# A change to a kernel

A Trainium2 kernel in raw Bass. Each change is traced through the code before it is run; then its result is given, and at the end why.

## The inputs

From the reference program:

~~~python
D_MODEL = 1024
BATCH = 1
SEQ = 512
DEPTH = 1
HEAD_DIM = 64
ROPE_THETA = 10000.0
RMS_EPS = 1e-6
NEG_INF = -1e30
BLOCK = 128
A_Q_HEADS = 8
A_KV_HEADS = 2
A_GROUP = A_Q_HEADS // A_KV_HEADS
WINDOW = 128
A_Q_WIDTH = A_Q_HEADS * HEAD_DIM
A_KV_WIDTH = A_KV_HEADS * HEAD_DIM
HY_WIDTH = D_MODEL // 2
HY_ORDER = 2
HY_DIRS = 2
HY_SHORT = 3
HY_BANDS = 16
HY_POS_DIM = 1 + 2 * HY_BANDS
HY_FILTER_HIDDEN = 64
HY_DECAY_TARGET = 1e-2
HY_FAST_PCT = 0.3
HY_SLOW_PCT = 1.5
C_HEADS = 4
C_WIDTH = C_HEADS * 2 * HEAD_DIM
N_BRANCH = 3
IN_SIZES = (A_Q_WIDTH, A_KV_WIDTH, A_KV_WIDTH, (HY_ORDER + 1) * HY_WIDTH, C_WIDTH, C_WIDTH, C_WIDTH, N_BRANCH * D_MODEL)
IN_COLS = sum(IN_SIZES)
IN_SPLITS = tuple(sum(IN_SIZES[:i + 1]) for i in range(len(IN_SIZES) - 1))
D_FF = -(-8 * D_MODEL // (3 * 256)) * 256
N_HEADS = D_MODEL // HEAD_DIM
N_FOX_HEADS = N_HEADS // 2
N_SB_HEADS = N_HEADS - N_FOX_HEADS
FOX_WIDTH = N_FOX_HEADS * HEAD_DIM
SB_WIDTH = N_SB_HEADS * HEAD_DIM
def setup_inputs(seed=0):
    out = dict(first_inputs(seed))
    for name, value in second_inputs(seed + 1).items():
        if name != "x":
            out[name + "_2"] = value
    return out
def setup_inputs(seed=0):
    import zlib
    import numpy as np
    out = dict(_drawn_inputs(seed))
    spreads = {}
    factors = {'sink_a': 8.0,
     'qn_a': 8.0,
     'kn_a': 8.0,
     'lam_q2': 2.769,
     'conv_b_2': 5.77,
     'subln_c': 3.019,
     'conv_b': 2.951,
     'filt_f1': 2.914,
     'filt_f2': 3.016,
     'fox_out_g_2': 3.291,
     'sb_out_g_2': 3.264,
     'ffn_norm_g_2': 2.796}
    for name, (base, spread) in spreads.items():
        noise = np.random.default_rng([zlib.crc32(name.encode()), seed]).standard_normal(out[name].shape)
        drawn = base * np.exp(spread * noise) if base else spread * noise
        out[name] = jnp.asarray(drawn.astype(out[name].dtype))
    for name, factor in factors.items():
        out[name] = (out[name] * factor).astype(out[name].dtype)
    return out
~~~

## The kernel

This version passes the check below. Parts that the changes do not touch are left out, as marked.

~~~python
import math
import numpy as np
import concourse.bass as bass
from concourse import mybir
F32 = mybir.dt.float32
F32R = mybir.dt.float32r
ALU = mybir.AluOpType
ACT = mybir.ActivationFunctionType
AX = mybir.AxisListType
S = 512
D = 1024
NEG = -1e30
EPS = 1e-6
LAM0 = 0.2
RAW, HL, LA = 3, 3, 2
# ... lines 16 to 51 left out
        for _ in range(nk // 2):
# ... lines 53 to 77 left out
    def wait_ge(self, s, n):
        if n > self.had.get(id(s), 0):
            self.e.wait_ge(s, n)
            self.had[id(s)] = n
class Flow:
    def __init__(self):
        self.beside, self.deferred = [], []
# ... lines 85 to 98 left out
        for _ in range(n):
# ... lines 100 to 108 left out
    done, bank, n, turn = {}, {}, 0, 0
# ... lines 110 to 113 left out
        bank[name] = 4 * turn if two else 3 if name == "fl" else 0
# ... lines 115 to 119 left out
def build(nc, d, out):
    B0 = 16512
    VEC, NV = vec_layout()
    TABLE, OFFS, _ = slot_table()
    RUN, PLACE, ORDER = run_order(TABLE)
    DONE, BANK = counts(RUN)
    n_slots = len(OFFS)
    def sb(name, kb, shape, dt=F32):
        return nc.alloc_sbuf_tensor_at(name, shape, dt, offset=B0 + int(kb * 1024))
    def sem(name):
        return nc.alloc_semaphore(name)
    AR = 75
    hThi = sb("hThi", 0, [128, 8, S], F32R)
    hTlo = sb("hTlo", 16, [128, 8, S], F32R)
    wraw = [sb(f"wraw{i}", 32 + 4 * i, [128, 1024]) for i in range(RAW)]
    whi = [sb(f"whi{i}", 44 + 4 * i, [128, 1024], F32R) for i in range(HL)]
    wlo = [sb(f"wlo{i}", 56 + 4 * i, [128, 1024], F32R) for i in range(HL)]
# ... lines 137 to 141 left out
    ps = [nc.alloc_psum_tensor(f"ps{i}", [128, 512], F32) for i in range(8)]
    def col(name, i=0, n=1, p=128):
        o, _ = VEC[name]
        return vec[0:p, o + i:o + i + n]
# ... lines 146 to 182 left out
    va = sb("va", AR + 96, [128, 4, 128])
    T8 = [sb(f"T8_{i}", AR + (98, 99.5, 101, 0)[i], [128, 384]) for i in range(4)]
    PT = [sb(f"PT{i}", AR + (102.5, 104, 1.5, 3)[i], [128, 384]) for i in range(4)]
    maskA = sb("maskA", AR + 105.5, [128, 384])
    st = sb("st", AR + 107, [128, 128])
# ... lines 188 to 193 stand in the diff
    Pc = [sb(f"Pc{i}", AR + 72 + 2 * i, [128, 512]) for i in range(6)]
    oc = sb("oc", AR + 84, [128, 512])
    ocs = sb("ocs", AR + 86, [128, 512])
    PTc = [sb(f"PTc{i}", AR + 88 + 2 * i, [128, 512]) for i in range(3)]
    ochi = sb("ochi", AR + 0, [128, 4, S], F32R)
# ... lines 199 to 239 left out
    heads = lambda ap, n: ap.rearrange("p (h d) -> p h d", h=n)
    in_vec, in_z, in_w3, in_dec, in_tab, in_inv = (
        sem(n) for n in ("in_vec", "in_z", "in_w3", "in_dec", "in_tab", "in_inv"))
    in_x = [sem(f"in_x{i}") for i in range(4)]
    in_res, in_mask, in_late, out_done = (
        sem(n) for n in ("in_res", "in_mask", "in_late", "out_done"))
    raw_in = [sem(f"raw_in{i}") for i in range(RAW)]
    hi_done = [sem(f"hi_done{i}") for i in range(HL)]
    lo_done = [sem(f"lo_done{i}") for i in range(HL)]
    slot_read = [sem(f"slot_read{i}") for i in range(HL)]
    blocks = sem("blocks")
    n_sq, n_rs, n_row, n_tr, n_hi, n_lo = (sem(n) for n in ("n_sq", "n_rs", "n_row", "n_tr", "n_hi", "n_lo"))
    f_mlp, f_sin, f_h, f_ws, f_gen, f_td, f_sq, f_acc, f_dft, f_et, f_cc, f_nrm, f_nv, f_np, l_v, l_e = (
        sem(n) for n in ("f_mlp", "f_sin", "f_h", "f_ws", "f_gen", "f_td", "f_sq", "f_acc", "f_dft", "f_et", "f_cc",
                         "f_nrm", "f_nv", "f_np", "l_v", "l_e"))
    cv_a, cv_v, y_sp, y_sv, y_tr, y_tk, y_fw, y_fv, y_fp, y_z, y_iv, y_iz, ob_hi, ob_lo = (
        sem(n) for n in ("cv_a", "cv_v", "y_sp", "y_sv", "y_tr", "y_tk", "y_fw", "y_fv", "y_fp", "y_z", "y_iv", "y_iz",
                         "ob_hi", "ob_lo"))
# ... lines 258 to 265 stand in the diff
    xT_tr, xT_tc, e_x, e_hi, e_lo, p_acc, q_mm, r_row, u_g, u_sr = (
        sem(n) for n in ("xT_tr", "xT_tc", "e_x", "e_hi", "e_lo", "p_acc", "q_mm", "r_row", "u_g", "u_sr"))
    u_si, u_m, u_hi, u_lo, v_a, v_v = (
        sem(n) for n in ("u_si", "u_m", "u_hi", "u_lo", "v_a", "v_v"))
    qk_c, sv_c, fv_c, fl_v, fl_a, fl_d = (
        sem(n) for n in ("qk_c", "sv_c", "fv_c", "fl_v", "fl_a", "fl_d"))
    s_mk = sem("s_mk")
    s_qk, s_z, s_ab, s_ln, s_sc, s_sum, s_tr, s_ev, s_pv = (
        sem(n) for n in ("s_qk", "s_z", "s_ab", "s_ln", "s_sc", "s_sum", "s_tr", "s_ev", "s_pv"))
    x_qk, x_mx, x_ex, x_tr, x_ea, x_ev, x_pv, x_nv = (
# ... lines 276 to 284 stand in the diff
        for i in range(first, first + n_s):
            if i == first + n_s - 1:
                slot_end[i] = (blocks, DONE[nm] + (4 if mode == "tok" else cols // 128))
            else:
                own[i % HL] += 1
                slot_end[i] = (slot_read[i % HL], own[i % HL])
    def width(i):
        return OFFS[ORDER[i]][1]
    def slots(flow, name, rate, split):
        first, n_s, n, mode = PLACE[name]
        nb = 4 if mode == "tok" else n // 128
        for s in range(n_s):
            split(first + s + 1 + LA)
            for b in range(nb):
                yield s, b, s == n_s - 1
                if b < nb - 1:
                    flow.pump((b + 1) * rate // nb - b * rate // nb)
            flow.tick()
            flow.pump(rate - (nb - 1) * rate // nb)
    w_units = [(n, h) for n in range(4) for h in (0, 4, 1, 5, 2, 6, 3, 7)]
# ... lines 305 to 307 left out
    def span_a(n):
        k0, k1 = max(n - 1, 0), min(n + 1, 3)
        return k0, 128 * (k1 - k0 + 1), 0 if n > 0 else 128
    def score_bank(u):
        return 4 + u if u < 4 else u % 3
    def tensor_program(t):
        w, flow = Seen(t), Flow()
        free = [[] for _ in range(8)]
        nothing = lambda *_: None
        def take(b):
            for s, n in free[b]:
                w.wait_ge(s, n)
        def mm(o, l, r, first, last):
            return t.matmul(o, l, r, start=first, stop=last)
        def across(b, c, src):
            return t.transpose(ps[b][:, c * 128:(c + 1) * 128], src, ident)
        def group(name, act, ready, freed, rate=1, more=False, beside=None, last=True):
            first, n_s, n, mode = PLACE[name]
            for s, b, end in slots(flow, name, rate, nothing):
                i, bank = first + s, BANK[name] + b
                h = i % HL
                if b == 0:
                    w.wait_ge(lo_done[h], i // HL + 1)
                if s == 0 and not more:
                    take(bank)
                if s == 0 and beside:
                    beside(b, bank)
                for kk in range(2):
                    k = 2 * s + kk
                    ready(k, b)
                    ahi, alo = act(k)
                    if mode == "tok":
                        c0, c1 = kk * n, kk * n + n
                        rows = slice(b * 128, b * 128 + 128)
                        o = ps[bank][:, 0:n]
                        mm(o, ahi[:, rows], whi[h][:, c0:c1], s == 0 and kk == 0 and not (more or beside), False)
                        mm(o, ahi[:, rows], wlo[h][:, c0:c1], False, False)
                        op = mm(o, alo[:, rows], whi[h][:, c0:c1], False, last and end and kk == 1)
                    else:
                        c0 = kk * n + b * 128
                        o = ps[bank][:]
                        mm(o, whi[h][:, c0:c0 + 128], ahi, s == 0 and kk == 0 and not (more or beside), False)
                        mm(o, whi[h][:, c0:c0 + 128], alo, False, False)
                        op = mm(o, wlo[h][:, c0:c0 + 128], ahi, False, last and end and kk == 1)
                if end:
                    op.then_inc(blocks, 1)
                    reader = freed(b)
                    free[bank] = [reader] if reader else []
                elif b == (4 if mode == "tok" else n // 128) - 1:
                    op.then_inc(slot_read[h], 1)
# ... lines 358 to 391 left out
        def filters():
# ... lines 393 to 405 left out
            for o in range(2):
                w.wait_ge(f_ws, 3 * o + 3)
                for tt in range(4):
                    for j in range(2):
                        take(4 + j)
                        mm(ps[4 + j][:], h2[:, tt * 128:(tt + 1) * 128], w3[:, 2 * o + j, :], True, True).then_inc(f_gen, 1)
# ... lines 412 to 432 left out
        def hyena():
            for o in range(2):
# ... lines 435 to 457 left out
                for c in range(4):
# ... lines 459 to 466 left out
                    free[b] = [(y_iz, 5 * q + 4)]
                    yield
        def rotary(r, b, nj):
# ... lines 470 to 472 left out
            take(bank)
            for j in range(nj):
                op = across(bank, j, src[:, j * 128:(j + 1) * 128])
            op.then_inc(r_t, 1)
            free[bank] = [(r_e, q + 1)]
        def rotary_group(name, r, nj, rate=1):
# ... lines 479 to 481 left out
            group(name, hT, h_ready(0), freed, rate)
        def window():
            w.wait_ge(r_e, 8)
            def scores(u):
                n, h = w_units[u]
                k0, wd, _ = span_a(n)
                take(4)
                take(5)
                for i in range(2):
                    base = 64 * i
                    mm(ps[4 + i][:, 0:wd], qaT[base:base + 64, h, n * 128:(n + 1) * 128],
                       kaT[base:base + 64, 0, k0 * 128:k0 * 128 + wd], True, True).then_inc(a_qk, 1)
# ... lines 494 to 526 stand in the diff
            w.wait_ge(vc_c, 4)
            def scores(u):
                n, h = c_units[u]
                for c in range(2):
                    take(4 + c)
                    mm(ps[4 + c][:], qcT[64 * c:64 * c + 64, h, n * 128:(n + 1) * 128], kcT[64 * c:64 * c + 64, h, :],
                       True, True).then_inc(c_qk, 1)
                    free[4 + c] = [(c_ex, 2 * u + c + 1)]
            def turn(u):
                w.wait_ge(c_cb, 4 * u + 4)
                take(6)
                for k in range(4):
                    op = across(6, k, Pc[2 * (u % 3)][:, k * 128:(k + 1) * 128])
                op.then_inc(c_tr, 1)
                free[6] = [(c_ev, u + 1)]
            def values(u):
                n, h = c_units[u]
                w.wait_ge(c_ev, u + 1)
                if h == 0:
                    take(7)
                for k in range(4):
                    op = mm(ps[7][:, h * 128:(h + 1) * 128], PTc[u % 3][:, k * 128:(k + 1) * 128],
                            vc[:, k, h * 128:(h + 1) * 128], k == 0, k == 3)
                op.then_inc(c_pv, 1)
                if h == 3:
                    free[7] = [(c_oc, n + 1)]
            def out(n):
                w.wait_ge(c_rn, 4 * n + 4)
                take(6)
                for k in range(4):
                    op = across(6, k, ocs[:, k * 128:(k + 1) * 128])
                op.then_inc(c_ot, 1)
                free[6] = [(oc_lo, n + 1)]
# ... lines 560 to 579 left out
        def stick():
            w.wait_ge(qk_c, 8)
            def scores(u):
# ... lines 583 to 588 left out
                for i in range(2):
                    mm(ps[4 + i][:, n * 128:wd], identR[:], mkR[:], False, True).then_inc(s_qk, 1)
# ... lines 591 to 599 left out
            def values(u):
                n, h = s_units[u]
                w.wait_ge(s_ev, u + 1)
                w.wait_ge(sv_c, n + 1)
                if h == 0:
                    take(7)
                for k in range(n + 1):
                    op = mm(ps[7][:, h * 64:(h + 1) * 64], PT2[u % 2][:, k * 128:(k + 1) * 128], sv[:, k, h * 64:(h + 1) * 64],
                            k == 0, k == n)
                op.then_inc(s_pv, 1)
                if h == 7:
                    free[7] = [(o_c, u // 8 + 1)]
# ... lines 612 to 622 left out
        def fox():
            def scores(u):
# ... lines 625 to 633 left out
                for i in range(2):
                    b = score_bank(u + i)
                    mm(ps[b][:, n * 128:wd], identR[:], mkR[:], False, True).then_inc(x_qk, 1)
# ... lines 637 to 645 left out
            def values(u):
                n, h = pairs[u]
                b = 6 if n > 1 else 7
                w.wait_ge(x_ea if u % 2 else x_ev, u // 2 + 1)
                w.wait_ge(fv_c, 4)
                if h == 0:
                    take(b)
                for k in range(n + 1):
                    op = mm(ps[b][:, h * 64:(h + 1) * 64], PTf[u % 4][:, k * 128:(k + 1) * 128], fv[:, k, h * 64:(h + 1) * 64],
                            k == 0, k == n)
                op.then_inc(x_pv, 1)
                if h == 7:
                    free[b] = [(x_nv, 2 * (13, 15, 29, 31).index(u) + 2)]
# ... lines 659 to 674 left out
        flow.beside += [filters(), hyena()]
        for g in range(3):
            group("hy%d" % g, hT, h_ready(0), lambda b: (cv_v, 2 * (4 * g + b) + 2), 2)
        for half in range(2):
            group("gB%d" % half, hT, h_ready(0), lambda b: (g_t, 4 * half + b + 1), 2)
        flow.drain()
        def four_steps():
            for _ in range(4):
                yield
        flow.beside.append(four_steps())
# ... lines 685 to 687 left out
        for half in range(2):
            group("bB%d" % half, lambda k: (obhi[:, k, :], oblo[:, k, :]), lambda k, b: w.wait_ge(ob_lo, 4),
                  lambda b: (b_v, 4 * half + b + 1), 2)
        flow.beside.append(window())
        rotary_group("qc", 2, 4, 2)
        rotary_group("kc", 3, 4, 2)
        group("vc", hT, h_ready(0), lambda b: (vc_c, b + 1), 2)
        flow.flush()
        for half in range(2):
            group("gA%d" % half, hT, h_ready(0), lambda b: (g_t, 8 + 4 * half + b + 1), 2)
# ... lines 698 to 704 stand in the diff
        flow.drain()
        flow.beside.append(x_turned())
        for half in range(2):
            group("bC%d" % half, lambda k: (ochi[:, k, :], oclo[:, k, :]), lambda k, b: w.wait_ge(oc_lo, 4),
                  lambda b: (b_v, 16 + 4 * half + b + 1), 2)
# ... lines 710 to 722 left out
        flow.beside.append(stick())
        group("sv", hT, h_ready(2), lambda b: (sv_c, b + 1))
        flow.beside.append(fox())
# ... lines 726 to 728 left out
        fox_go.append(True)
        flow.drain()
        for half in range(2):
# ... lines 732 to 739 left out
        for half in range(2):
# ... lines 741 to 744 left out
            group("vd%d" % half, lambda k: (achi[:, k, :], aclo[:, k, :]), lambda k, b: w.wait_ge(u_lo, 22 + k + 1),
                  lambda b: None, beside=x_back)
    def vector_program(v):
        w, flow = Seen(v), Flow()
        state = [0]
# ... lines 750 to 760 stand in the diff
                if end:
                    evac(b, ps[BANK[name] + b], DONE[name] + b + 1)
        def scaled(i):
            w.wait_ge(n_rs, 3 * i + 3)
            v.tensor_scalar(x1[:, i, :], x1[:, i, :], small[:, 8 + i:9 + i], None, ALU.mult).then_inc(n_row, 1)
        def norm():
            for k in range(8):
                w.wait_ge(n_hi, k + 1)
                v.scalar_tensor_tensor(hTlo[:, k, :], ps[(4 + k) % 8][:], col("g1", k), hThi[:, k, :].bitcast(F32),
                                       ALU.mult, ALU.subtract).then_inc(n_lo, 1)
# ... lines 771 to 780 left out
        def sine(q, src, b, f):
# ... lines 782 to 784 left out
            v.tensor_scalar(ma[0][:], src, col(b, p=64), col(f, p=64), ALU.add, ALU.mult).then_inc(f_sin, 1)
# ... lines 786 to 788 left out
            v.tensor_scalar(ma[2][:], ma[1][:], MAGIC, None, ALU.subtract).then_inc(f_sin, 1)
# ... lines 790 to 795 left out
        def filters():
# ... lines 797 to 801 left out
            for o in range(2):
                f, b = w3[:, 2 * o, :], w3[:, 2 * o + 1, :]
                v.tensor_tensor(ma[0][:], f, b, ALU.add).then_inc(f_ws, 1)
                v.tensor_tensor(b, f, b, ALU.subtract).then_inc(f_ws, 1)
# ... lines 806 to 814 left out
            v.tensor_tensor(small[:, 41:42], small[:, 39:40], small[:, 38:39], ALU.subtract).then_inc(l_v, 1)
            w.wait_ge(l_v, 3)
            v.tensor_scalar(lam, small[:, 41:42], LAM0, None, ALU.subtract).then_inc(l_v, 1)
            yield
            w.wait_ge(in_dec, 16)
            for o in range(2):
# ... lines 821 to 828 left out
                for kt in range(2):
                    for j, dst in enumerate((Cre[o], Cim[o])):
# ... lines 831 to 835 left out
                        v.tensor_tensor(dst[:, 2 + kt, :], a_, b_, ALU.subtract).then_inc(f_cc, 1)
# ... lines 837 to 842 left out
        def hyena():
            def odd_half(o, c, src):
                v.tensor_tensor(sd[:, c, 256:512], src[:, c, 0:256], src[:, c, 256:512][:, ::-1], ALU.subtract).then_inc(y_sv, 1)
# ... lines 846 to 848 left out
            for o in range(2):
# ... lines 850 to 866 left out
                for c in range(4):
# ... lines 868 to 884 left out
                    else:
                        w.wait_ge(ob_hi, c + 1)
                        v.tensor_tensor(oblo[:, c, :], uT[2][:, c, :], obhi[:, c, :].bitcast(F32), ALU.subtract).then_inc(ob_lo, 1)
                    yield
        def conv(g):
            def evac(b, p, done):
# ... lines 891 to 893 left out
                v.scalar_tensor_tensor(dst[:, 1:S], p[:, 0:S - 1], col("cw", f), dst[:, 1:S], ALU.mult, ALU.add).then_inc(cv_v, 1)
# ... lines 895 to 898 left out
        def rope_tables():
            cosv, sinv = (col(n, 0, 256).rearrange("p (t d) -> p t d", t=4) for n in ("cos", "sin"))
            for gi, nm in enumerate(("qna", "kna", "qnc", "knc")):
                o, _ = VEC[nm]
# ... lines 903 to 908 left out
        def rotary(r, n_heads):
            def evac(b, p, done):
# ... lines 911 to 915 left out
                v.tensor_reduce(ss, heads(q0, n_heads), AX.X, ALU.add).then_inc(r_s, 1)
# ... lines 917 to 921 left out
                def times_cos():
# ... lines 923 to 926 left out
                    v.tensor_tensor(heads(q0, n_heads), heads(r_, n_heads), cg, ALU.mult).then_inc(r_m, 1)
                def times_sin():
# ... lines 929 to 932 left out
                    sg = rt[:, 2 * r + 1, b, :].rearrange("p (e d) -> p e d", e=2).unsqueeze(1).to_broadcast([128, n_heads, 2, 32])
# ... lines 934 to 938 left out
                waiting.append((scale, times_cos, times_sin, add))
                if b % 2:
# ... lines 941 to 949 left out
                    def sums():
                        two[0][3]()
                        two[1][3]()
                    flow.later(1 + b // 2, products)
                    flow.later(2 + b // 2, sums)
            return evac
        def window():
            w.wait_ge(in_mask, 16)
            w.wait_ge(r_tab, 1)
            w.wait_ge(blocks, DONE["bB1"] + 4)
# ... lines 960 to 990 stand in the diff
                m, gt = merged[:, 4 * half + b, :], gate[half][:, b, :]
                w.wait_ge(blocks, done)
                w.wait_ge(g_t, 8 * j + 4 * half + b + 1)
                v.scalar_tensor_tensor(gt if j else m, gt, 1.0, p[:], ALU.add, ALU.mult).then_inc(b_v, 1)
# ... lines 995 to 1001 left out
                def low():
                    w.wait_ge(m_hi, k + 1)
                    v.scalar_tensor_tensor(mlo[:, k, :], m, 0.5, mhi[:, k, :].bitcast(F32), ALU.mult, ALU.subtract).then_inc(m_lo, 1)
                flow.later(1, low)
            return evac
        def differential():
            w.wait_ge(l_v, 4)
            def highest(u):
                o = 24 + 16 * (u % 4)
                for c in range(2):
                    oo = o + 8 * c
                    w.wait_ge(c_qk, 2 * u + c + 1)
                    v.tensor_reduce(st[:, oo:oo + 1], ps[4 + c][:], AX.X, ALU.max).then_inc(c_mx, 1)
                    w.wait_ge(c_mx, 4 * u + 2 * c + 1)
                    v.tensor_scalar(st[:, oo + 1:oo + 2], st[:, oo:oo + 1], -0.125, None, ALU.mult).then_inc(c_mx, 1)
            def combine(u):
# ... lines 1018 to 1021 left out
                v.reciprocal(st[:, o + 3:o + 4], st[:, o + 10:o + 11]).then_inc(c_cb, 1)
# ... lines 1023 to 1025 left out
                v.reciprocal(st[:, c:c + 1], st[:, o + 2:o + 3]).then_inc(c_cb, 1)
                w.wait_ge(c_cb, 4 * u + 3)
                v.scalar_tensor_tensor(P0[:], P1[:], st[:, o + 4:o + 5], P0[:], ALU.mult, ALU.add).then_inc(c_cb, 1)
# ... lines 1029 to 1036 left out
            def squares(n):
# ... lines 1038 to 1040 left out
                v.tensor_reduce(st[:, 100:104], heads(oc[:], 4), AX.X, ALU.add).then_inc(c_ss, 1)
            def low(n):
                w.wait_ge(oc_hi, n + 1)
                v.scalar_tensor_tensor(oclo[:, :, n * 128:(n + 1) * 128], ps[6][:].rearrange("p (j t) -> p j t", j=4),
                                       col("subln"), ochi[:, :, n * 128:(n + 1) * 128].bitcast(F32), ALU.mult,
                                       ALU.subtract).then_inc(oc_lo, 1)
# ... lines 1047 to 1058 left out
        def residual(names, n, gain):
            def low(f):
                w.wait_ge(e_hi, 8 * (n - 1) + f + 1)
                v.scalar_tensor_tensor(hTlo[:, f, :], xT[:, f, :], col(gain, f), hThi[:, f, :].bitcast(F32), ALU.mult,
                                       ALU.subtract).then_inc(e_lo, 1)
# ... lines 1064 to 1141 left out
        def stick():
# ... lines 1143 to 1153 left out
            def sums(u):
                wd = 128 * (s_units[u][0] + 1)
                L, nr = Lb[u % 5], W5[u % 3]
                w.wait_ge(s_ab, 2 * u + 2)
                w.wait_ge(s_ln, 2 * u + 2)
                v.tensor_tensor_scan(nr[:, 0:wd][:, ::-1], nr[:, 0:wd][:, ::-1], L[:, 0:wd][:, ::-1], 0.0, ALU.add,
                                     ALU.subtract).then_inc(s_sc, 1)
                w.wait_ge(s_sc, u + 1)
                v.tensor_tensor(L[:, 0:wd], zb[u % 3][:, 0:wd], nr[:, 0:wd], ALU.add).then_inc(s_sum, 1)
# ... lines 1163 to 1171 left out
        def fox():
# ... lines 1173 to 1175 left out
            def lowest(u):
                n, h = pairs[u]
                wd, c = 128 * (n + 1), u % 6
                T, p = Tf[u % 6], ps[score_bank(u)]
# ... lines 1180 to 1191 left out
            def shares(q, n):
                u = (13, 15, 29, 31)[q]
                c, b = 48 + 8 * n, 6 if n > 1 else 7
                w.wait_ge(x_ex, u + 1)
                if q:
                    w.wait_ge(x_nv, 2 * q)
                v.reciprocal(st2[:, 40:48], st2[:, c:c + 8]).then_inc(x_nv, 1)
                w.wait_ge(x_nv, 2 * q + 1)
                w.wait_ge(x_pv, u + 1)
                w.wait_ge(o_sc, 3 * (4 + q))
                w.wait_ge(o_sq, 4 + q)
                v.tensor_tensor(heads(W5[3][:], 8), heads(ps[b][:], 8), st2[:, 40:48].unsqueeze(2).to_broadcast([128, 8, 64]),
                                ALU.mult).then_inc(x_nv, 1)
# ... lines 1205 to 1236 left out
        for half in range(2):
# ... lines 1238 to 1240 left out
        v.tensor_scalar(nsink, col("sink", 0, 8), -1.0, None, ALU.mult).then_inc(r_tab, 1)
# ... lines 1242 to 1244 left out
        for half in range(2):
# ... lines 1246 to 1251 left out
        for half in range(2):
# ... lines 1253 to 1255 left out
        for half in range(2):
            group("bA%d" % half, branch(1, half), 2)
        for half in range(2):
# ... lines 1259 to 1261 left out
        for half in range(2):
# ... lines 1263 to 1282 left out
        for half in range(2):
# ... lines 1284 to 1304 left out
    def scalar_program(a):
        w, flow = Seen(a), Flow()
        state = [0]
        def split(upto):
            while state[0] < min(upto, n_slots):
                i = state[0]
                h = i % HL
                w.wait_ge(raw_in[h], 16 * (i // RAW + 1))
                if i >= HL:
                    w.wait_ge(*slot_end[i - HL])
                a.activation(whi[h][:, 0:width(i)], wraw[h][:, 0:width(i)], ACT.Copy).then_inc(hi_done[h], 1)
                state[0] += 1
        def group(name, evac, rate=1):
            for _, b, end in slots(flow, name, rate, split):
                if end:
                    evac(b, ps[BANK[name] + b], DONE[name] + b + 1)
# ... lines 1321 to 1329 left out
        def filters():
# ... lines 1331 to 1340 left out
            for o in range(2):
                for tt in range(4):
                    for j, src in enumerate((fs, fd)):
# ... lines 1344 to 1352 left out
                        if tt == 0 and j == 1:
                            w.wait_ge(f_sq, 9 * o + 2)
                            a.activation(sq[1][0:1, :], sq[0][0:1, :], ACT.Copy).then_inc(f_sq, 1)
                    yield
                for kt in range(2):
                    for j in range(2):
# ... lines 1359 to 1362 left out
                        a.activation(et[j][:], ps[4 + 2 * j][:], ACT.Copy).then_inc(f_et, 1)
                    yield
        def hyena():
            for o in range(2):
                yield
                for tt in range(4):
                    w.wait_ge(y_tr, 4 * o + tt + 1)
                    a.activation(tok[:, tt, :], ps[4 + tt][:], ACT.Copy).then_inc(y_tk, 1)
# ... lines 1371 to 1373 left out
                for c in range(4):
# ... lines 1375 to 1382 left out
                    a.activation(dv[c % 2][:], uT[o][:, c, :], ACT.Copy, scale=col("hd", q)).then_inc(y_z, 1)
                    if o == 1:
                        w.wait_ge(y_iz, 5 * q + 5)
                        a.activation(obhi[:, c, :], uT[2][:, c, :], ACT.Copy).then_inc(ob_hi, 1)
                    yield
        def conv(g):
            def evac(b, p, done):
# ... lines 1390 to 1393 left out
                a.activation(uT[g][:, b, :], p[:], ACT.Identity, bias=col("cb", f), scale=col("cw", 12 + f)).then_inc(cv_a, 1)
# ... lines 1395 to 1406 left out
        def rotary(r, n_heads, dst, with_v=False):
            def evac(b, p, done):
# ... lines 1409 to 1411 left out
                if with_v:
                    a.activation(va[:, b, :], p[:, 128:256], ACT.Copy)
                if r > 1:
                    w.wait_ge(r_t, q - 3)
                a.activation(r_, p[:, 0:wd], ACT.Copy).then_inc(r_c, 1)
# ... lines 1417 to 1422 left out
                def across():
                    w.wait_ge(r_t, q + 1)
                    nj = wd // 128
                    a.activation(dst[:, :, b * 128:(b + 1) * 128], ps[bank][:, 0:wd].rearrange("p (j t) -> p j t", j=nj),
                                 ACT.Copy).then_inc(r_e, 1)
                flow.later(3 + b // 2 if r else 5, across)
            return evac
# ... lines 1430 to 1457 stand in the diff
            w.wait_ge(r_a, 16)
            a.activation(vc[:, b, :], p[:], ACT.Copy).then_inc(vc_c, 1)
        def differential():
            def shares(u):
                o = 24 + 16 * (u % 4)
                for c in range(2):
                    oo = o + 8 * c
                    w.wait_ge(c_mx, 4 * u + 2 * c + 2)
                    if u >= 3:
                        w.wait_ge(c_tr, u - 2)
                    a.activation(Pc[2 * (u % 3) + c][:], ps[4 + c][:], ACT.Exp, bias=st[:, oo + 1:oo + 2], scale=0.125,
                                 accum_out=st[:, oo + 2:oo + 3]).then_inc(c_ex, 1)
            def evac(u):
# ... lines 1471 to 1473 left out
                a.activation(PTc[u % 3][:], ps[6][:], ACT.Copy).then_inc(c_ev, 1)
# ... lines 1475 to 1479 left out
            def high(n):
                w.wait_ge(c_ot, n + 1)
                a.activation(ochi[:, :, n * 128:(n + 1) * 128], ps[6][:].rearrange("p (j t) -> p j t", j=4), ACT.Copy,
                             scale=col("subln")).then_inc(oc_hi, 1)
# ... lines 1484 to 1493 left out
        def branch_c(half):
            def evac(b, p, done):
                k = 4 * half + b
                def high():
                    if half and b % 2:
                        w.wait_ge(b_d, b // 2 + 1)
                    else:
                        w.wait_ge(b_p, 8 + (k + 1 if half == 0 else 5 + b // 2))
                    w.wait_ge(blocks, DONE["bA1"] + 4)
                    w.wait_ge(c_pv, 16)
                    a.activation(mhi[:, k, :], merged[:, k, :], ACT.Copy, scale=0.5).then_inc(m_hi, 1)
                flow.later(1, high)
            return evac
        def x_turned():
            w.wait_ge(c_pv, 16)
            for k in range(8):
                w.wait_ge(xT_tr, k + 1)
                a.activation(xT[:, k, :], ps[4 + k % 4][:], ACT.Copy).then_inc(xT_tc, 1)
                yield
        def residual(names, n, gain):
            for half in range(2):
                def evac(b, p, done):
                    f = 4 * half + b
                    w.wait_ge(e_x, 8 * (n - 1) + f + 1)
                    a.activation(hThi[:, f, :], xT[:, f, :], ACT.Copy, scale=col(gain, f)).then_inc(e_hi, 1)
                group(names % half, evac)
        def ffn(tag, n):
            for j in range(11):
                def plain(b, p, done):
# ... lines 1523 to 1528 left out
                    a.activation(achi[:, f, :], ft[i - 2][:], ACT.Copy).then_inc(u_hi, 1)
                def conved(b, p, done):
# ... lines 1531 to 1535 left out
                    a.activation(ft[i][:], vt[q % 4][:], ACT.Identity, bias=col("cb2", c), scale=col("cw2", 88 + c)).then_inc(v_a, 1)
                    if b < 2:
                        return
                    def tail():
# ... lines 1540 to 1542 left out
                        a.activation(achi[:, f, :], ft[i - 2][:], ACT.Copy).then_inc(u_hi, 1)
# ... lines 1544 to 1610 left out
        def fox():
            def shares(u):
                n, h = pairs[u]
                T, c, wd = Tf[u % 6], u % 6, 128 * (n + 1)
                w.wait_ge(x_mx, u + 1)
                a.activation(T[:, 0:wd], T[:, 0:wd], ACT.Exp, bias=st2[:, c:c + 1], scale=-1.0,
                             accum_out=st2[:, 48 + 8 * n + h:49 + 8 * n + h]).then_inc(x_ex, 1)
# ... lines 1618 to 1655 left out
        for half in range(2):
# ... lines 1657 to 1662 left out
        for half in range(2):
# ... lines 1664 to 1669 left out
        for half in range(2):
# ... lines 1671 to 1673 left out
        for half in range(2):
            group("bA%d" % half, none, 2)
        for half in range(2):
# ... lines 1677 to 1679 left out
        for half in range(2):
# ... lines 1681 to 1689 left out
        flow.beside.append(stick())
        group("sv", copied(sv, sv_c))
        flow.beside.append(fox())
# ... lines 1693 to 1695 left out
        fox_go.append(True)
        flow.drain()
        for half in range(2):
# ... lines 1699 to 1701 left out
        def last_squares(b, p, done, half):
# ... lines 1703 to 1706 left out
            a.activation(junk[:], p[:], ACT.Square, accum_out=small[:, c:c + 1]).then_inc(n_sq, 1)
            if half:
                w.wait_ge(n_rs, 16 + 2 * b + 2)
                w.wait_ge(w_y, b + 1)
                a.activation(ys[:, 2 * b, :], y0[:, b, :], ACT.Copy, scale=small[:, 8 + b:9 + b]).then_inc(w_0, 1)
        for half in range(2):
# ... lines 1713 to 1730 stand in the diff
            q, c = 3 * i, 48 + 2 * i
            w.wait_ge(n_sq, 2 * i + 1)
            g.tensor_scalar(small[:, i:i + 1], small[:, c:c + 1], 1.0 / D, EPS, ALU.mult, ALU.add).then_inc(n_rs, 1)
            w.wait_ge(n_sq, 2 * i + 2)
            w.wait_ge(n_rs, q + 1)
# ... lines 1736 to 1738 left out
            g.tensor_tensor(small[:, 8 + i:9 + i], small[:, 4 + i:5 + i], col("mhalf"), ALU.pow).then_inc(n_rs, 1)
        def filters():
# ... lines 1741 to 1744 left out
            for o in range(2):
# ... lines 1746 to 1763 left out
                g.tensor_tensor(small[:, 28:32], small[:, 24:28], col("mhalf", 0, 4), ALU.pow).then_inc(f_np, 1)
        def hyena():
# ... lines 1766 to 1772 left out
            for o in range(2):
                yield
                yield
                for f in range(4):
# ... lines 1777 to 1779 left out
                    g.tensor_tensor(U[:, f, :], U[:, f, :], t0[:], ALU.subtract).then_inc(y_fp, 1)
# ... lines 1781 to 1789 left out
        def rotary(r, n_heads):
            def evac(b):
# ... lines 1792 to 1797 left out
                g.tensor_tensor(ss, ms, col("mhalf", 0, n_heads), ALU.pow).then_inc(r_r, 1)
# ... lines 1799 to 1809 left out
        def differential():
            def root(n):
                w.wait_ge(c_ss, n + 1)
                g.tensor_scalar(st[:, 104:108], st[:, 100:104], 1.0 / 128, EPS, ALU.mult, ALU.add).then_inc(c_rn, 1)
                w.wait_ge(c_rn, 4 * n + 1)
                g.tensor_tensor(st[:, 108:112], st[:, 104:108], col("mhalf", 0, 4), ALU.pow).then_inc(c_rn, 1)
                w.wait_ge(c_rn, 4 * n + 2)
                g.tensor_scalar(st[:, 112:116], st[:, 108:112], 1.0 - LAM0, 0.0, ALU.mult, ALU.add).then_inc(c_rn, 1)
# ... lines 1818 to 1839 left out
        def spread(n):
            w.wait_ge(r_row, 2 * n - 1)
            g.tensor_tensor(small[:, 8:12], small[:, 12:16], col("mhalf", 0, 4), ALU.pow).then_inc(p_acc, 1)
            w.wait_ge(p_acc, 17 * n)
            g.tensor_tensor(sqt[:].rearrange("p (i t) -> p i t", i=4), ident.unsqueeze(1).to_broadcast([128, 4, 128]),
                            small[:, 8:12].unsqueeze(2).to_broadcast([128, 4, 128]), ALU.mult).then_inc(p_acc, 1)
# ... lines 1846 to 1854 left out
        def out_norm_scale(q):
# ... lines 1856 to 1858 left out
            g.tensor_tensor(st2[:, 82:83], st2[:, 81:82], col("mhalf"), ALU.pow).then_inc(o_sc, 1)
# ... lines 1860 to 1869 left out
        def fox():
            for u in range(38):
                while u == 3 and not fox_go:
# ... lines 1873 to 1877 left out
        none = lambda b: None
        def four_steps():
            for _ in range(4):
                yield
        g.memset(ones[:], 1.0).then_inc(p_acc, 1)
# ... lines 1883 to 1889 stand in the diff
        for half in range(2):
            group("gB%d" % half, none, 2)
        flow.drain()
        flow.beside.append(four_steps())
        group("qa", rotary(0, 8), 2)
        flow.drain()
# ... lines 1896 to 1902 stand in the diff
        flow.flush()
        for half in range(2):
            group("gA%d" % half, none, 2)
        flow.drain()
        flow.beside.append(differential())
        for half in range(2):
            group("bA%d" % half, branch(1, half), 2)
        for half in range(2):
            group("gC%d" % half, none, 2)
        flow.drain()
        flow.beside.append(iter(range(8)))
        for half in range(2):
# ... lines 1915 to 1926 left out
        flow.beside.append(stick())
        group("sv", none)
        flow.beside.append(fox())
# ... lines 1930 to 1934 left out
        for half in range(2):
# ... lines 1936 to 1941 left out
        def last_roots(b):
            w.wait_ge(n_rs, 16 + 2 * b + 1)
            g.tensor_tensor(small[:, 8 + b:9 + b], small[:, 4 + b:5 + b], col("mhalf"), ALU.pow).then_inc(n_rs, 1)
        group("vd0", none)
        group("vd1", last_roots)
    def sync_program(s):
        w = Seen(s)
        def weights(first, end):
            for i in range(first, min(end, n_slots)):
                o, wd = OFFS[ORDER[i]]
                if i >= RAW:
                    w.wait_ge(lo_done[i % RAW], i // RAW)
                s.dma_start(wraw[i % RAW][:, 0:wd], d["ws"][o:o + 128 * wd].rearrange("(p c) -> p c", p=128)).then_inc(
# ... lines 1955 to 1993 left out
    with nc.Block() as block:
        @block.sync
        def _(e):
            sync_program(e)
        @block.tensor
        def _(e):
            tensor_program(e)
        @block.vector
        def _(e):
            vector_program(e)
        @block.scalar
        def _(e):
            scalar_program(e)
        @block.gpsimd
        def _(e):
# ... lines 2009 to 2032 left out
    half = lambda a: np.ascontiguousarray(a.astype(f).reshape(2, 128, 512).transpose(1, 0, 2))
# ... lines 2034 to 2041 left out
def _layout(inp):
# ... lines 2043 to 2045 left out
    VEC, NV = vec_layout()
# ... lines 2047 to 2081 left out
    def pack(name, w):
        first, n_s, n, _ = TABLE[name]
# ... lines 2084 to 2093 left out
    for i, nm in enumerate(("qc", "kc", "vc")):
        pack(nm, w[:, 2304 + 512 * i:2816 + 512 * i])
    for i, nm in enumerate(("gA", "gB", "gC")):
# ... lines 2097 to 2099 left out
    for nm, src in (("bA", g["w_oa"][0][hp]), ("bB", g["w_ob"][0]), ("bC", g["w_oc"][0]), ("wo", g["w_out"][0]),
                    ("dn", g["ffn_w2"][0]), ("xo", np.roll(g["w_out_2"][0], 512, axis=0)), ("vd", g["w_down_2"][0])):
# ... lines 2102 to 2109 left out
    for nm, o in (("fq", 0), ("fk", 512), ("fv", 1024), ("sq", 1544), ("sk", 2056), ("sv", 2568)):
# ... lines 2111 to 2131 left out
~~~

## The check

Each version is built for the chip and then run in the instruction-level simulator with its race detector on. The run must end, and the outputs must be finite and agree with the reference within bounds. A version can fail by a data race, a semaphore race, a deadlock, NaN or inf, wrong values, a read of memory that it has not written, or a refusal by the build. The simulator fills memory that was never written with NaN and refuses most reads of bytes that still belong to an earlier tile.

## Change 1, to the kernel above

~~~diff
--- before.py
+++ after.py
@@ -188,6 +188,7 @@
     qcT = sb("qcT", AR + 107.5, [128, 4, S])
     kcT = sb("kcT", AR + 115.5, [128, 4, S])
     vc = sb("vc", AR + 123.5, [128, 4, 512])
+    osb = sb("osb", AR + 6, [128, 512])
     oahi = sb("oahi", AR + 48, [128, 4, S], F32R)
     oalo = sb("oalo", AR + 56, [128, 4, S], F32R)
     merged = sb("merged", AR + 16, [128, 8, S])
@@ -258,8 +259,8 @@
     g_t, b_v, b_p, b_d, m_hi, m_lo = (sem(n) for n in ("g_t", "b_v", "b_p", "b_d", "m_hi", "m_lo"))
     r_tab, r_c, r_q, r_s, r_r, r_x, r_g, r_m, r_a, r_t, r_e, vc_c = (
         sem(n) for n in ("r_tab", "r_c", "r_q", "r_s", "r_r", "r_x", "r_g", "r_m", "r_a", "r_t", "r_e", "vc_c"))
-    a_qk, a_mx, a_ex, a_nm, a_tr, a_ev, a_pv, oa_hi, oa_lo = (
-        sem(n) for n in ("a_qk", "a_mx", "a_ex", "a_nm", "a_tr", "a_ev", "a_pv", "oa_hi", "oa_lo"))
+    a_qk, a_mx, a_ex, a_nm, a_tr, a_ev, a_pv, oa_t, oa_hi, oa_lo = (
+        sem(n) for n in ("a_qk", "a_mx", "a_ex", "a_nm", "a_tr", "a_ev", "a_pv", "oa_t", "oa_hi", "oa_lo"))
     c_qk, c_mx, c_ex, c_cb, c_tr, c_ev, c_pv, c_oc, c_sq, c_ss, c_rn, c_ot, oc_hi, oc_lo = (
         sem(n) for n in ("c_qk", "c_mx", "c_ex", "c_cb", "c_tr", "c_ev", "c_pv", "c_oc", "c_sq", "c_ss", "c_rn", "c_ot",
                          "oc_hi", "oc_lo"))
@@ -276,9 +277,6 @@
         sem(n) for n in ("x_qk", "x_mx", "x_ex", "x_tr", "x_ea", "x_ev", "x_pv", "x_nv"))
     o_c, o_sq, o_sc, o_tr, o_hi, o_lo = (sem(n) for n in ("o_c", "o_sq", "o_sc", "o_tr", "o_hi", "o_lo"))
     w_y, w_0, w_1 = (sem(n) for n in ("w_y", "w_0", "w_1"))
-    on_pool = set()
-    for nm in ("qc", "kc", "vc", "hy0", "hy1", "hy2"):
-        on_pool |= set(range(PLACE[nm][0], PLACE[nm][0] + PLACE[nm][1]))
     slot_end, own = {}, [0] * HL
     for nm, nk, cols, mode in RUN:
         first, n_s, _, _ = PLACE[nm]
@@ -494,33 +492,47 @@
                     free[4 + i] = [(a_mx, u + i + 1)]
             def turn(u):
                 wd = span_a(w_units[u][0])[1]
-                w.wait_ge(a_nm, 3 * u + 3)
+                w.wait_ge(a_ex, 2 * u + 2)
                 take(6)
+                read = [(a_ev, u + 1)]
+                if u >= 10 and u % 8 in (2, 3, 4, 5):
+                    read.append(out((u - 10) // 8, u % 8 - 2))
                 for k in range(wd // 128):
                     op = across(6, k, T8[u % 4][:, k * 128:(k + 1) * 128])
                 op.then_inc(a_tr, 1)
-                free[6] = [(a_ev, u + 1)]
+                free[6] = read
             def values(u):
-                n, h = w_units[u]
+                n, c, i = u // 8, u % 8, u % 2
                 k0, wd, _ = span_a(n)
-                w.wait_ge(a_ev, u + 2)
-                if h == 0:
+                w.wait_ge(a_ev, u + 1)
+                if c == 0:
                     take(7)
                 for k in range(wd // 128):
-                    for i in range(2):
-                        op = mm(ps[7][64 * i:64 * i + 64, h * 128:(h + 1) * 128], va[:, k0 + k, 64 * i:64 * i + 64],
-                                PT[(u + i) % 4][:, k * 128:(k + 1) * 128], k == 0, k == wd // 128 - 1)
-                        if k == wd // 128 - 1:
-                            op.then_inc(a_pv, 1)
-                if h == 3:
-                    free[7] = [(oa_lo, n + 1)]
-            for u in range(36):
+                    op = mm(ps[7][:, c * 64:(c + 1) * 64], PT[u % 4][:, k * 128:(k + 1) * 128],
+                            va[:, k0 + k, 64 * i:64 * i + 64], k == 0, k == wd // 128 - 1)
+                op.then_inc(a_pv, 1)
+                if c == 7:
+                    free[7] = [(a_nm, 3 * n + 3)]
+            def out(n, k):
+                w.wait_ge(a_nm, 3 * n + 3)
+                across(6, 3, osb[:, k * 128:(k + 1) * 128]).then_inc(oa_t, 1)
+                return oa_lo, 4 * n + k + 1
+            def last_out():
+                w.wait_ge(a_nm, 12)
+                take(6)
+                for k in range(4):
+                    op = across(6, k, osb[:, k * 128:(k + 1) * 128])
+                op.then_inc(oa_t, 1)
+                free[6] = [(oa_lo, 13)]
+            for u in range(38):
                 if 3 <= u < 35:
                     turn(u - 3)
                 if u < 32 and u % 2 == 0:
                     scores(u)
-                if u >= 5 and u % 2:
-                    values(u - 5)
+                if 4 <= u < 36:
+                    values(u - 4)
+                if u == 37:
+                    last_out()
                 yield
         def differential():
             w.wait_ge(r_e, 16)
@@ -698,7 +710,7 @@
         flow.drain()
         flow.beside.append(differential())
         for half in range(2):
-            group("bA%d" % half, lambda k: (oahi[:, k, :], oalo[:, k, :]), lambda k, b: w.wait_ge(oa_lo, 4),
+            group("bA%d" % half, lambda k: (oahi[:, k, :], oalo[:, k, :]), lambda k, b: w.wait_ge(oa_lo, 13),
                   lambda b: (b_v, 8 + 4 * half + b + 1), 2)
         for half in range(2):
             group("gC%d" % half, hT, h_ready(0), lambda b: (g_t, 16 + 4 * half + b + 1), 2)
@@ -750,11 +762,10 @@
         def split(upto):
             while state[0] < min(upto, n_slots):
                 i = state[0]
-                if i not in on_pool:
-                    h = i % HL
-                    w.wait_ge(hi_done[h], i // HL + 1)
-                    v.tensor_tensor(wlo[h][:, 0:width(i)], wraw[h][:, 0:width(i)], whi[h][:, 0:width(i)].bitcast(F32),
-                                    ALU.subtract).then_inc(lo_done[h], 1)
+                h = i % HL
+                w.wait_ge(hi_done[h], i // HL + 1)
+                v.tensor_tensor(wlo[h][:, 0:width(i)], wraw[h][:, 0:width(i)], whi[h][:, 0:width(i)].bitcast(F32),
+                                ALU.subtract).then_inc(lo_done[h], 1)
                 state[0] += 1
         def group(name, evac, rate=1):
             for _, b, end in slots(flow, name, rate, split):
@@ -960,31 +971,46 @@
             def lowest(u):
                 n, h = w_units[u]
                 _, wd, m0 = span_a(n)
-                T, c = T8[u % 4], 24 + 8 * (u % 4)
+                T, c = T8[u % 4], 24 + u % 4
                 w.wait_ge(a_qk, u + 1)
                 if u >= 4:
                     w.wait_ge(a_tr, u - 3)
                 v.tensor_tensor_reduce(T[:, 0:wd], ps[4 + u % 2][:, 0:wd], maskA[:, m0:m0 + wd], -0.125, nsink[:, h:h + 1],
                                        ALU.add, ALU.min, st[:, c:c + 1]).then_inc(a_mx, 1)
-            def shares(u):
-                T, c, wd = T8[u % 4], 24 + 8 * (u % 4), span_a(w_units[u][0])[1]
-                w.wait_ge(a_ex, 2 * u + 2)
-                v.tensor_tensor(st[:, c + 4:c + 5], st[:, c + 2:c + 3], st[:, c + 3:c + 4], ALU.add).then_inc(a_nm, 1)
-                w.wait_ge(a_nm, 3 * u + 1)
-                v.reciprocal(st[:, c + 5:c + 6], st[:, c + 4:c + 5]).then_inc(a_nm, 1)
-                w.wait_ge(a_nm, 3 * u + 2)
-                v.tensor_scalar(T[:, 0:wd], T[:, 0:wd], st[:, c + 5:c + 6], None, ALU.mult).then_inc(a_nm, 1)
-            def low(n):
-                w.wait_ge(oa_hi, n + 1)
-                v.tensor_tensor(oalo[:, :, n * 128:(n + 1) * 128], ps[7][:].rearrange("p (j t) -> p j t", j=4),
-                                oahi[:, :, n * 128:(n + 1) * 128].bitcast(F32), ALU.subtract).then_inc(oa_lo, 1)
-            for u in range(36):
+            def sums(n):
+                c = 28 + 8 * (n % 2)
+                w.wait_ge(a_ex, 16 * n + 16)
+                if n:
+                    w.wait_ge(a_nm, 3 * n)
+                v.tensor_tensor(st[:, 0:8], st[:, c:c + 8], st[:, c + 16:c + 24], ALU.add).then_inc(a_nm, 1)
+                w.wait_ge(a_nm, 3 * n + 1)
+                v.reciprocal(st[:, 8:16], st[:, 0:8]).then_inc(a_nm, 1)
+            def divided(n):
+                w.wait_ge(a_nm, 3 * n + 2)
+                w.wait_ge(a_pv, 8 * n + 8)
+                if n:
+                    w.wait_ge(oa_t, 4 * n)
+                v.tensor_tensor(heads(osb[:], 8), heads(ps[7][:], 8), st[:, 8:16].unsqueeze(2).to_broadcast([128, 8, 64]),
+                                ALU.mult).then_inc(a_nm, 1)
+            def low(n, k):
+                w.wait_ge(oa_hi, 4 * n + k + 1)
+                v.tensor_tensor(oalo[:, k, n * 128:(n + 1) * 128], ps[6][:, 384:512],
+                                oahi[:, k, n * 128:(n + 1) * 128].bitcast(F32), ALU.subtract).then_inc(oa_lo, 1)
+            def last_low():
+                w.wait_ge(oa_hi, 13)
+                v.tensor_tensor(oalo[:, :, 384:512], ps[6][:].rearrange("p (j t) -> p j t", j=4),
+                                oahi[:, :, 384:512].bitcast(F32), ALU.subtract).then_inc(oa_lo, 1)
+            for u in range(38):
                 if u < 32:
                     lowest(u)
-                if 1 <= u <= 32:
-                    shares(u - 1)
-                if u >= 4 and w_units[u - 4][1] == 7:
-                    low(w_units[u - 4][0])
+                if u >= 9 and u % 8 == 1:
+                    sums(u // 8 - 1)
+                if u >= 11 and u % 8 == 3:
+                    divided(u // 8 - 1)
+                if 13 <= u < 36 and u % 8 in (5, 6, 7, 0):
+                    low((u - 13) // 8, (u - 13) % 8)
+                if u == 37:
+                    last_low()
                 yield
         def branch(j, half):
             def evac(b, p, done):
@@ -1430,28 +1456,34 @@
         def window():
             w.wait_ge(blocks, DONE["bB1"] + 4)
             def shares(u):
-                T, c, wd = T8[u % 4], 24 + 8 * (u % 4), span_a(w_units[u][0])[1]
+                T, c, wd, s = T8[u % 4], 24 + u % 4, span_a(w_units[u][0])[1], 28 + u % 16
                 w.wait_ge(a_mx, u + 1)
+                if u >= 16:
+                    w.wait_ge(a_nm, 3 * (u // 8) - 5)
                 a.activation(T[:, 0:wd], T[:, 0:wd], ACT.Exp, bias=st[:, c:c + 1], scale=-1.0,
-                             accum_out=st[:, c + 2:c + 3]).then_inc(a_ex, 1)
-                a.activation(st[:, c + 3:c + 4], col("sink", w_units[u][1]), ACT.Exp, bias=st[:, c:c + 1]).then_inc(a_ex, 1)
+                             accum_out=st[:, s:s + 1]).then_inc(a_ex, 1)
+                a.activation(st[:, s + 16:s + 17], col("sink", w_units[u][1]), ACT.Exp, bias=st[:, c:c + 1]).then_inc(a_ex, 1)
             def evac(u):
                 wd = span_a(w_units[u][0])[1]
                 w.wait_ge(a_tr, u + 1)
                 if u >= 4:
                     w.wait_ge(a_pv, u - 3)
                 a.activation(PT[u % 4][:, 0:wd], ps[6][:, 0:wd], ACT.Copy).then_inc(a_ev, 1)
-            def high(n):
-                w.wait_ge(a_pv, 8 * n + 8)
-                a.activation(oahi[:, :, n * 128:(n + 1) * 128], ps[7][:].rearrange("p (j t) -> p j t", j=4),
-                             ACT.Copy).then_inc(oa_hi, 1)
-            for u in range(36):
+            def high(n, k):
+                w.wait_ge(oa_t, 4 * n + k + 1)
+                a.activation(oahi[:, k, n * 128:(n + 1) * 128], ps[6][:, 384:512], ACT.Copy).then_inc(oa_hi, 1)
+            def last_high():
+                w.wait_ge(oa_t, 13)
+                a.activation(oahi[:, :, 384:512], ps[6][:].rearrange("p (j t) -> p j t", j=4), ACT.Copy).then_inc(oa_hi, 1)
+            for u in range(38):
                 if 3 <= u < 35:
                     evac(u - 3)
+                if 13 <= u < 36 and u % 8 in (5, 6, 7, 0):
+                    high((u - 13) // 8, (u - 13) % 8)
                 if u < 32:
                     shares(u)
-                if u >= 4 and w_units[u - 4][1] == 7:
-                    high(w_units[u - 4][0])
+                if u == 37:
+                    last_high()
                 yield
         def values(b, p, done):
             w.wait_ge(blocks, done)
@@ -1713,18 +1745,9 @@
             group("vd%d" % half, lambda b, p, done: last_squares(b, p, done, half))
     def gpsimd_program(g):
         w, flow = Seen(g), Flow()
-        state = [0]
-        def split(upto):
-            while state[0] < min(upto, n_slots):
-                i = state[0]
-                if i in on_pool:
-                    h = i % HL
-                    w.wait_ge(hi_done[h], i // HL + 1)
-                    g.tensor_tensor(wlo[h][:, 0:width(i)], wraw[h][:, 0:width(i)], whi[h][:, 0:width(i)].bitcast(F32),
-                                    ALU.subtract).then_inc(lo_done[h], 1)
-                state[0] += 1
+        nothing = lambda *_: None
         def group(name, evac, rate=1):
-            for _, b, end in slots(flow, name, rate, split):
+            for _, b, end in slots(flow, name, rate, nothing):
                 if end:
                     evac(b)
         def roots(i):
@@ -1883,7 +1906,6 @@
         w.wait_ge(in_vec, 16)
         for i in range(4):
             roots(i)
-        split(LA)
         flow.beside += [filters(), hyena()]
         for i in range(3):
             group("hy%d" % i, none, 2)
@@ -1896,7 +1918,7 @@
         group("kva", rotary(1, 2))
         for half in range(2):
             group("bB%d" % half, none, 2)
-        flow.beside.append(iter(range(36)))
+        flow.beside.append(iter(range(38)))
         group("qc", rotary(2, 8), 2)
         group("kc", rotary(3, 8), 2)
         group("vc", none, 2)
~~~

### Trace

1. The diff in order.
- `osb`, [128,512] F32, at AR+6 to AR+8.
- New semaphore `oa_t`.
- `on_pool` is gone.
- Tensor `window`: `turn` waits on `a_ex`. `values` goes per unit into `ps[7]` columns c*64. `out` and `last_out` transpose `osb` into `ps[6]`. There are 38 steps.
- `bA` waits for `oa_lo` 13.
- Vector `split` takes every slot.
- Vector `window`: `sums`, `divided`, `low`, `last_low`; `st` columns 0-15, 24-27 and 28-59.
- Scalar `window`: sum slots 28+u%16 and 44+u%16, plus `high` and `last_high`.
- Gpsimd: no split, and 38 empty steps.

2. Is the head layout kept? `w_units` orders heads 0,4,1,5,2,6,3,7, so c = u%8 and i = u%2 is the kv head. Columns 128k to 128k+127 of `osb` hold c = 2k and 2k+1, heads k and k+4. Transposed, they give partitions 0-63 = head k and 64-127 = head k+4. The old code wrote `ps[7][64*i...]` at column block h, the same layout, so the packed `bA` weights still fit. Operands: PT is [keys, queries] as stationary and `va` [keys, 64] as moving, giving [queries, 64]. Contraction is over keys.

3. Is normalisation equivalent? `T` is exp(-T + bias), at most 1. For unit u the slot is s = 28+u%16 and the sink slot is s+16. For n=0, `sums` reads 28:36 and 44:52. For n=1 it reads 36:44 and 52:60, and n=3 repeats n=1. Units 24-31 have u%16 = 8..15, slots 36..43, which matches. The output columns are divided per head through the broadcast over 64. The values agree.

4. Sum slot reuse. Unit 16 writes columns 28 and 44 after `a_nm` 3*2-5 = 1, which is the add of `sums(0)`. Unit 24 waits for 4, the add of `sums(1)`. `sums(n)` waits for `a_ex` 16n+16, both exps of unit 8n+7. The adds rewrite `st[:, 0:8]` after `a_nm` 3n. The reciprocal waits for 3n+1 and `divided` for 3n+2, so the same-engine reads that the Trainium skill's VectorE page warns can be stale are all covered.

5. Bias and T8 reuse. `lowest(4)` writes column 24 and `T8[0]` after `a_tr` 1. `turn(0)` waited for `a_ex` 2, so both exps of unit 0 are complete. Unit 31 waits for `a_tr` 28, the turn of unit 27. The removed vector `shares` held a wait on `a_ex`; this chain replaces it.

6. PT and `ps[7]`. `evac(4)` waits for `a_pv` 1; `a_pv` now rises once per unit and totals 32. `values(0)` waits for `a_ev` 1 and `values(31)` for 32. Unit 8 is c=0, so `take(7)` waits for `a_nm` 3, the completed `divided(0)`. That read waits for `a_pv` 8. Each column group in the bank closes before the next begins with start, so clearing written bits harms no open sum; the data stay, as the skill's PSUM page states.

7. `ps[6]` sharing. `turn(10)` does `take(6)`, then `out(0,0)` into columns 384:512, then at most three blocks into 0:384. Could scalar `evac(11)` read the bank while vector `low(0,0)` reads it? The skill's PSUM page counts read against read as a collision. `free[6]` after turn 10 is `(a_ev, 11)` and `(oa_lo, 1)`. `turn(11)` waits for both, and `evac(11)` waits for `a_tr` 12. In the same step, `evac(10)` precedes `high` on ScalarE's FIFO, and `low` waits for `oa_hi`. The bank always has one user.

8. Index match. Turns u = 10-13, 18-21, 26-29 give n = 0, 1, 2 and k = 0..3. They run at steps 13-16, 21-24 and 29-32. `high` and `low` fire at steps with u%8 in 5,6,7,0 from 13 on, so step 16 gives (0,3) and step 32 gives (2,3). `oa_t`, `oa_hi` and `oa_lo` reach 12, then 13 at step 37. `bA` waits for 13.

9. `osb`. `divided` runs at steps 11, 19, 27, 35. For n=1 it waits for `oa_t` 4, all four transposes of block 0; for n=3, 12. `out` waits for `a_nm` 3n+3. `last_out` waits for `a_nm` 12 and the `a_ev` 32 in `free[6]`. Every new read follows its writer.

10. Deadlock by step. Tensor step 12 needs vector step 11, which needs tensor step 11 (`a_pv` 8), which needs scalar step 10 (`a_ev` 8). Vector step 9 needs `a_ex` 16, scalar step 7, which needs `a_tr` 5 from tensor step 7. Step 37 runs tensor, then scalar, then vector. No requirement points to a later step, and all four engines now count 38.

11. Placement of `osb`. `T8[3]`, `PT[2]` and `PT[3]` fill AR+0 to AR+4.5; `merged` starts at AR+16. `ochi` covers AR+0 to AR+8, but its first write follows `c_ot`, issued on the tensor queue after `last_out`; scalar also waited for `oa_t` 13. The scratch of lines 146 to 182 is left out, so a rotary buffer there cannot be excluded.

12. `st` columns 0-15. `qc` and `kc` run beside the window, and the homes of their `ss` and `ms` are not printed. The old window begins at 24, so something may own the low columns. The lines shown place nothing there during the window; `differential` writes only later, with vector past `a_ex` 64. This stays open.

13. Split moved to vector. `slots` calls `split(first + s + 1 + LA)` before yielding, so slots 0, 1 and 2 are done at the first slot of `hy0`, with or without an earlier call. `lo_done[h]` rises once per slot, from one engine. Can vector stall on `hi_done`? Slot s+2 needs scalar, which needs tensor to end slot s-1, whose side steps vector has already issued. Other groups run vector like this. The lost gpsimd waits on `hi_done` guarded its own `wlo` writes; whether unseen gpsimd work leaned on them cannot be read here.

14. Operand legality. `divided` takes one PSUM input and one SBUF input; `low` likewise. Gpsimd gains no PSUM operand. `oalo[:, k, ...]` keeps its F32R dtype, and only TensorE reads it. Nothing here is illegal.

15. Weighing. No fault follows from the printed lines. The riskiest new access is the shared `ps[6]`, closed by `free[6] = read` with `oa_lo` in it. The remaining risk is a data race on `st[:, 0:16]` or `osb` against rotary scratch that is not shown. The forecast is a pass.

Verdict before the run: it passes the check (chance of passing: 77 in 100).

### Result

The version passed the check. It also gave the right result on a Trainium2 chip.

## Why change 1 passed

A near version failed with a data race:

~~~text
PsumBankConflict: PSUM bank conflict (core 0): Activation READ(ps6) and the earlier PE WRITE(ps6) both use PSUM bank 6, partitions 0-31, and nothing orders them: the earlier instruction is PE instruction #1249 and engine Activation is only synchronized with PE instructions through #1248.
Prior Instruction I-2233 :  PE Matmult out=[dt.float32@ps6_set+384:[[512, 128], [1, 128]]] in=[dt.float32@vec_60_set+798:[[1576, 128], [1, 128]], dt.float32@osb_136_set:[[512, 128], [1, 128]]] start_tensor_calc=True stop_tensor_calc=True is_transpose=True tile_size=(128, 128) tile_position=(0, 0)  update:S[oa_t]++1
[cut]
~~~

From that version to this one:

~~~diff
--- before.py
+++ after.py
@@ -495,8 +495,11 @@
                 w.wait_ge(a_ex, 2 * u + 2)
                 take(6)
+                read = [(a_ev, u + 1)]
+                if u >= 10 and u % 8 in (2, 3, 4, 5):
+                    read.append(out((u - 10) // 8, u % 8 - 2))
                 for k in range(wd // 128):
                     op = across(6, k, T8[u % 4][:, k * 128:(k + 1) * 128])
                 op.then_inc(a_tr, 1)
-                free[6] = [(a_ev, u + 1)]
+                free[6] = read
             def values(u):
                 n, c, i = u // 8, u % 8, u % 2
@@ -514,5 +517,5 @@
                 w.wait_ge(a_nm, 3 * n + 3)
                 across(6, 3, osb[:, k * 128:(k + 1) * 128]).then_inc(oa_t, 1)
-                free[6].append((oa_lo, 4 * n + k + 1))
+                return oa_lo, 4 * n + k + 1
             def last_out():
                 w.wait_ge(a_nm, 12)
@@ -525,6 +528,4 @@
                 if 3 <= u < 35:
                     turn(u - 3)
-                if 13 <= u < 36 and u % 8 in (5, 6, 7, 0):
-                    out((u - 13) // 8, (u - 13) % 8)
                 if u < 32 and u % 2 == 0:
                     scores(u)
~~~

The shared bank `ps[6]` is the place most easily broken. PE writes a transpose of `osb` into columns 384:512, while ScalarE's `evac` reads the turned scores in 0:384 of the same bank. The rule is in the message and in the skill's PSUM page: two engines may not use one bank and quadrant unordered, even at disjoint columns.

In the near version, step 13 ran `turn(10)`, whose last block raised `a_tr`, and only then `out(0, 0)`. `evac(10)` was released by `w.wait_ge(a_tr, u + 1)`, so nothing ordered it against the later transpose. The message shows that pair: the Matmult from `osb` updating `oa_t` is PE #1249, and Activation is synchronized only through #1248, likely the last score block. The exact Activation instruction is cut, and is likely `evac(10)`.

This version calls `out` after `take(6)` and before the score blocks. PE matmuls complete in program order, so `op.then_inc(a_tr, 1)` on the last block covers the `osb` transpose too. Both readers, the ScalarE pair `evac` and `high` and then VectorE's `low`, start after it, and `low` waits for `oa_hi`. `free[6] = read` holds `turn(11)` until `a_ev` 11 and `oa_lo` 1.

The trace in hindsight. The forecast was right. Step 7 decided it: it has `out(0,0)` ahead of the score blocks, but never says that `a_tr` therefore covers that transpose for `evac(10)`.

Step 15 is false where it says the bank is "closed by `free[6] = read` with `oa_lo` in it". The near version also put `oa_lo` in that list, through `free[6].append((oa_lo, 4 * n + k + 1))`, and still raced. The closing fact is the place of `out` before `op.then_inc(a_tr, 1)`.

Steps 11, 12 and 13 left doubts on unprinted lines: scratch under `osb`, owners of `st[:, 0:16]`, and gpsimd work after the lost waits. The pass settles these for the checker; the chip run gave the right result.

To carry over. When an extra PE write is put into a PSUM bank that another engine reads on a semaphore, check that the write follows PE's waits for the bank's earlier readers, as here it follows `take(6)`, and that it is issued before the matmul that raises that semaphore, or that PE has first waited for that reader too, as `last_out` does for `a_ev` 32, or that the reader waits for the write's own increment, as `high` does for `oa_t`. A wait that guards only the bank's next reuse does not order that reader.
